# A change to a kernel

A Trainium2 kernel in Tile for eight cores. Each change is traced through the code before it is run; then its result is given, and at the end why.

## The inputs

From the reference program:

~~~python
D_MODEL = 1024
BATCH = 1
SEQ = 2048
DEPTH = 1
D_MIX = D_MODEL
D_CONV = D_MIX // 2
CONV_GROUPS = 8
CONV_WIDTH = 3
D_DELTA = D_MIX - D_CONV
DN_HEADS = 4
DN_HEAD_DIM = D_DELTA // DN_HEADS
DN_CONV_WIDTH = 4
DN_CHUNK = 64
N_GROUPS = 4
EXPERTS_PER_GROUP = 8
N_EXPERTS = N_GROUPS * EXPERTS_PER_GROUP
TOP_K = 2
D_EXPERT = D_MODEL // 4
MOE_BLOCK = 128
LN_EPS = 1e-5
RMS_EPS = 1e-6
DEEP_ALPHA = (2 * DEPTH) ** 0.25
DEEP_BETA = (8 * DEPTH) ** -0.25
IN_SPLITS = [D_CONV, D_CONV, D_CONV, 3 * D_DELTA, D_DELTA, DN_HEADS, DN_HEADS]
D_IN = sum(IN_SPLITS)
kernel_name = "hymba_conv_gdn_hiermoe_deepnorm_adaln"
_drawn_inputs = setup_float32
def setup_float32(seed: int = 0) -> dict:
    key = jax.random.key(0)
    ks = jax.random.split(key, 24)
    f32 = jnp.float32
    nrm = lambda k, shape, s: jax.random.normal(k, shape, f32) * s
    dt = jnp.exp(jax.random.uniform(ks[10], (DEPTH, DN_HEADS), f32, math.log(1e-3), math.log(1e-1)))
    return {
        "x": nrm(ks[0], (BATCH, SEQ, D_MODEL), 1.0),
        "c": nrm(ks[1], (BATCH, D_MODEL), 1.0),
        "w_ada": nrm(ks[2], (DEPTH, D_MODEL, 6 * D_MODEL), D_MODEL ** -0.5),
        "b_ada": nrm(ks[3], (DEPTH, 6 * D_MODEL), 0.01),
        "w_in": nrm(ks[4], (DEPTH, D_MODEL, D_IN), D_MODEL ** -0.5),
        "conv_w": nrm(ks[5], (DEPTH, CONV_WIDTH, D_CONV), CONV_WIDTH ** -0.5),
        "conv_norm_w": 1.0 + nrm(ks[6], (DEPTH, D_CONV), 0.01),
        "dn_conv_w": nrm(ks[7], (DEPTH, DN_CONV_WIDTH, 3 * D_DELTA), DN_CONV_WIDTH ** -0.5),
        "dn_A_log": jnp.log(jax.random.uniform(ks[8], (DEPTH, DN_HEADS), f32, 1.0, 16.0)),
        "dn_dt_bias": dt + jnp.log(-jnp.expm1(-dt)),
        "dn_norm_w": 1.0 + nrm(ks[9], (DEPTH, DN_HEAD_DIM), 0.01),
        "w_out": nrm(ks[11], (DEPTH, D_MIX, D_MODEL), D_MIX ** -0.5 * DEEP_BETA),
        "ln1_g": 1.0 + nrm(ks[12], (DEPTH, D_MODEL), 0.01),
        "ln1_b": nrm(ks[13], (DEPTH, D_MODEL), 0.01),
        "w_grp": nrm(ks[14], (DEPTH, D_MODEL, N_GROUPS), D_MODEL ** -0.5),
        "b_grp": nrm(ks[15], (DEPTH, N_GROUPS), 0.01),
        "w_exp": nrm(ks[16], (DEPTH, D_MODEL, N_EXPERTS), D_MODEL ** -0.5),
        "b_exp": nrm(ks[17], (DEPTH, N_EXPERTS), 0.01),
        "w_gate": nrm(ks[18], (DEPTH, N_EXPERTS, D_MODEL, D_EXPERT), D_MODEL ** -0.5),
        "w_up": nrm(ks[19], (DEPTH, N_EXPERTS, D_MODEL, D_EXPERT), D_MODEL ** -0.5),
        "w_down": nrm(ks[20], (DEPTH, N_EXPERTS, D_EXPERT, D_MODEL), D_EXPERT ** -0.5 * DEEP_BETA),
        "ln2_g": 1.0 + nrm(ks[21], (DEPTH, D_MODEL), 0.01),
        "ln2_b": nrm(ks[22], (DEPTH, D_MODEL), 0.01),
    }
def setup_float32(seed=0):
    import zlib
    import numpy as np
    out = dict(_drawn_inputs(seed))
    spreads = {}
    factors = {'b_ada': 3.171,
     'conv_norm_w': 8.0,
     'dn_norm_w': 8.0,
     'ln1_g': 3.837,
     'ln1_b': 3.66,
     'b_grp': 33.462,
     'b_exp': 8.0,
     'ln2_g': 30.684,
     'ln2_b': 31.103}
    for name, (base, spread) in spreads.items():
        noise = np.random.default_rng([zlib.crc32(name.encode()), seed]).standard_normal(out[name].shape)
        drawn = base * np.exp(spread * noise) if base else spread * noise
        out[name] = __import__('jax').numpy.asarray(drawn.astype(out[name].dtype))
    for name, factor in factors.items():
        out[name] = (out[name] * factor).astype(out[name].dtype)
    return out
def setup_inputs():
    return {k: jnp.asarray(v).astype(jnp.bfloat16) for k, v in setup_float32(0).items()}
~~~

## The kernel

This version passes the check below. Parts that the changes do not touch are left out, as marked.

~~~python
import numpy as np
from concourse import mybir
import concourse.bass as bass
from concourse.libnrt import CoreAddress, get_dma_mask_from_physical, logical_to_physical_core_id
F32, F16, BF, FR = mybir.dt.float32, mybir.dt.float16, mybir.dt.bfloat16, mybir.dt.float32r
ALU, ACT = mybir.AluOpType, mybir.ActivationFunctionType
G8 = [list(range(8))]
CAP = 48
ALPHA = 2.0 ** 0.25
LN_EPS, RMS_EPS = 1e-5, 1e-6
def input_shard_spec():
    return {}
def const_tables():
# ... lines 14 to 16 left out
    for lv in range(7):
        b = 1 << lv
# ... lines 19 to 23 left out
def kernel(tc, ins, outs):
# ... lines 25 to 30 left out
    V, S, G, T = nc.vector, nc.scalar, nc.gpsimd, nc.tensor
    def mm(o, l, r, start=True, stop=True):
        return T.matmul(o, l, r, start=start, stop=stop)
    def rsqrt(o, i, eps, tmp, scale=1.0):
        S.activation(tmp, i, ACT.Ln, bias=eps, scale=scale)
        S.activation(o, tmp, ACT.Exp, scale=-0.5)
    def silu(o, p, th, pc):
        V.tensor_scalar(pc, p, -40.0, None, ALU.max)
        S.activation(th, pc, ACT.Exp, scale=-1.0)
        S.activation(th, th, ACT.Ln, bias=1.0)
        S.activation(th, th, ACT.Exp, scale=-1.0)
        V.tensor_tensor(o, th, pc, ALU.mult)
    from contextlib import ExitStack
    top = ExitStack()
    with top:
        per = top.enter_context(tc.sbuf_pool(name="persist", bufs=1))
        S.preload_act_table_set("natural_log_exp_and_others")
        epst = per.tile([128, 3], F32, name="epst")
        V.memset(epst[:, 2:3], LN_EPS / ALPHA ** 2)
        V.memset(epst[:, 0:1], RMS_EPS)
        V.memset(epst[:, 1:2], LN_EPS)
        pid = nc.sync.partition_id()
        K16 = per.tile([128, 11 * 128 + CAP], F16, name="K16")
        K32 = per.tile([128, 256], F32, name="K32")
        ident, triu = K16[:, 0:128], K16[:, 128:256]
        blk64 = K16[:, 9 * 128:1280]
        ident32, triu32 = K32[:, 0:128], K32[:, 128:256]
        identb = per.tile([128, 128], BF, name="identb")
        ones32 = per.tile([128, 128], F32, name="ones32")
        onesb = per.tile([128, 128], FR, name="onesb")
        modT = per.tile([128, 8, 6], F32, name="modT")
        modT48 = modT[:].rearrange("p r i -> p (r i)")
        prm = per.tile([128, 128], F32, name="prm")
        prmB = per.tile([128, 37], F32, name="prmB")
        xt = per.tile([128, 2, 1024], BF, name="xt")
        wo16 = per.tile([128, 8, 1024], F16, name="wo16", tag="wo16")
# ... lines 67 to 77 stand in the diff
            browA = p1.tile([2, 128], BF, name="browA")
            browB = p1.tile([4, 128], BF, name="browB")
            wadaA = p1.tile([128, 8, 256], BF, name="wadaA", tag="hT")
            wadaB = p1.tile([128, 8, 512], BF, name="wadaB", tag="vkuw")
            xh = p1.tile([3, 1024], BF, name="xh", tag="Lm")
            wz = p1.tile([128, 8, 520], BF, name="wz")
            alog = p1.tile([128, 2, 4], BF, name="alog")
            hm = p1.tile([128, 1], F32, name="hm")
            nc.sync.dma_start(out=crow[:], in_=ins["c"][0].rearrange("(k p) -> k p", p=128))
            nc.sync.dma_start(out=K16[:, 0:256], in_=c16[:, 0:256])
            wav = ins["w_ada"][0].rearrange("(k p) n -> p k n", p=128)
            nc.sync.dma_start(out=wadaA[:], in_=wav[:, :, bass.ds(pid * 256, 256)])
            nc.sync.dma_start(out=browA[:], in_=ins["b_ada"][0, bass.ds(pid * 256, 256)].rearrange("(k p) -> k p", p=128))
            rows = 0
            prow_at = {}
            for nm, r in (("conv_w", 12), ("dn_conv_w", 48)):
                ap = ins[nm][0].rearrange("t (m p) -> (t m) p", p=128)
# ... lines 95 to 97 left out
            for c in range(2):
                nc.sync.dma_start(out=xt[:, c, :], in_=ins["x"][0, bass.ds(pid * 256 + c * 128, 128), :])
            nc.sync.dma_start(out=xh[:], in_=ins["x"][0, bass.ds((pid * 256 + 2045) % 2048, 3), :])
            nc.sync.dma_start(out=hm[:], in_=hmask[bass.ds(pid, 1), :].rearrange("o p -> p o"))
            wiv = ins["w_in"][0].rearrange("(k p) n -> p k n", p=128)
# ... lines 103 to 112 left out
            for i, nm in enumerate(("dn_A_log", "dn_dt_bias")):
                nc.sync.dma_start(out=alog[:, i, :], in_=ins[nm][0:1, :].to_broadcast([128, 4]))
            V.memset(ones32[:], 1.0)
            V.tensor_copy(onesb[:], ones32[:])
            V.tensor_copy(identb[:], ident)
# ... lines 118 to 122 left out
            silu(cs[:, 0], pc[:, 0:8], cs[:, 0], cs[:, 1])
            V.tensor_copy(cT[:], cs[:, 0])
            V.tensor_tensor(cl[:], cs[:, 0], cT[:], ALU.subtract)
            pm = ps()
            mm(pm[:, 0:2], browA[:], identb[0:2, 0:2], True, False)
            for kk in range(8):
                for i in range(2):
                    mm(pm[:, i:i + 1], wadaA[:, kk, i * 128:(i + 1) * 128], cT[:, kk:kk + 1], False, False)
                    mm(pm[:, i:i + 1], wadaA[:, kk, i * 128:(i + 1) * 128], cl[:, kk:kk + 1], False, kk == 7 and i == 1)
            mymod = p1.tile([128, 6], F32, name="mymod")
            modA = per.tile([128, 8, 2], F32, name="modA")
            modB = per.tile([128, 8, 4], F32, name="modB")
            V.tensor_copy(mymod[:, 0:2], pm[:, 0:2])
# ... lines 136 to 140 left out
            V.tensor_copy(modT48[:, 0:16], mA)
# ... lines 142 to 144 left out
            load_win(1536, 2048)
            nc.sync.dma_start(out=K32[:], in_=c32[:, :])
            nc.sync.dma_start(out=K16[:, 256:], in_=c16[:, 256:])
            for q, nm in enumerate(("ln1_g", "ln1_b", "ln2_g", "ln2_b")):
                nc.sync.dma_start(out=prowB[8 * q:8 * q + 8, :], in_=ins[nm][0].rearrange("(m p) -> m p", p=128))
            nc.sync.dma_start(out=prowB[32:36, :], in_=ins["conv_norm_w"][0].rearrange("(m p) -> m p", p=128))
            nc.sync.dma_start(out=prowB[36:37, :], in_=ins["dn_norm_w"][0].rearrange("(m p) -> m p", p=128))
            load_win(2560, 3072)
            nc.sync.dma_start(out=wadaB[:], in_=wav[:, :, bass.ds(2048 + pid * 512, 512)])
            nc.sync.dma_start(out=browB[:], in_=ins["b_ada"][0, bass.ds(2048 + pid * 512, 512)].rearrange("(k p) -> k p", p=128))
            load_win(512, 768)
# ... lines 156 to 161 stand in the diff
            mm(pp[:, 0:rows], prow[0:rows, :], identb[0:rows, 0:rows])
            V.tensor_copy(prm[:, 0:rows], pp[:, 0:rows])
            at = prow_at
            diag = p1.tile([128, 60, 128], BF, name="diag")
            for n in [12 + t * 12 + m for m in (4, 5, 6, 7, 0, 1, 2, 3, 8, 9, 10, 11) for t in range(4)] + list(range(12)):
                if n < 12 or (n - 12) % 12 >= 8:
                    G.tensor_scalar_mul(diag[:, n, :], identb[:], prm[:, n:n + 1])
                elif n % 2:
                    V.tensor_scalar(diag[:, n, :], identb[:], prm[:, n:n + 1], None, ALU.mult)
                else:
                    S.activation(diag[:, n, :], identb[:], ACT.Copy, scale=prm[:, n:n + 1])
            hT = p1.tile([128, 8, 260], F16, name="hT", tag="hT")
            s1p = p1.tile([128, 8], F32, name="s1p")
            V.tensor_scalar_add(s1p[:], modT48[:, 8:16], 1.0)
            pxh = ps(BF, 1024)
            for k in range(8):
                T.transpose(pxh[:, 4 * k:4 * k + 3], xh[:, k * 128:(k + 1) * 128], identb[0:3, 0:3])
            px = []
            for q in range(2):
                p = pf(BF, 1024)
                for k in range(4):
                    for c in range(2):
                        T.transpose(p[:, k * 256 + c * 128:k * 256 + c * 128 + 128], xt[:, c, (q * 4 + k) * 128:(q * 4 + k + 1) * 128], identb[:])
# ... lines 185 to 187 left out
            V.tensor_tensor(hh[:, :, 0:3], pxh_v, s1p[:].unsqueeze(2).to_broadcast([128, 8, 3]), ALU.mult)
            V.tensor_tensor(hh[:, :, 0:3], hh[:, :, 0:3], modT48[:, 0:8].unsqueeze(2).to_broadcast([128, 8, 3]), ALU.add)
            V.tensor_scalar_mul(hT[:, :, 1:4], hh[:, :, 0:3], hm[:, 0:1])
            for k in range(8):
                src = px[k // 4][:, (k % 4) * 256:(k % 4) * 256 + 256]
                if k % 3 == 2:
                    S.activation(hT[:, k, 4:260], src, ACT.Identity, bias=modT48[:, k:k + 1], scale=s1p[:, k:k + 1])
                else:
                    V.tensor_scalar(hT[:, k, 4:260], src, s1p[:, k:k + 1], modT48[:, k:k + 1], ALU.mult, ALU.add)
# ... lines 197 to 215 left out
            def gates1():
                V.tensor_copy(dtb[:], alog[:, 1, :])
                V.tensor_tensor(sa[:], ba[:, :, 4:8], dtb[:].unsqueeze(1).to_broadcast([128, 2, 4]), ALU.add)
# ... lines 219 to 224 left out
                V.scalar_tensor_tensor(sg[:], sg[:], -1.0, aexp[:].unsqueeze(1).to_broadcast([128, 2, 4]), ALU.mult, ALU.mult)
# ... lines 226 to 241 left out
            def decays(hp):
                pr = ps()
                dec = wk.tile([128, 2, 2, 128], F32, name="dec", tag="th")
                decT = wk.tile([128, 2, 2, 128], F32, name="decT", tag="th")
                for h2 in range(2):
                    h = hp * 2 + h2
                    for c in range(2):
                        mm(pr[:, (h2 * 2 + c) * 128:(h2 * 2 + c + 1) * 128], sg[:, c, h:h + 1].to_broadcast([128, 128]), triu32)
# ... lines 250 to 259 left out
                V.tensor_tensor(decT16[:, sl].rearrange("p h c t -> p (h c) t"), decT16[:, sl].rearrange("p h c t -> p (h c) t"),
                                triu.unsqueeze(1).to_broadcast([128, 4, 128]), ALU.mult)
# ... lines 262 to 265 left out
            def proj(col0, hp):
                raw = wk.tile([128, 2, 260], F16, name="raw", bufs=4)
                for i in range(2):
                    p = ps()
                    inproj(p[:, 0:259], col0 + (hp * 2 + i) * 128)
                    S.copy(raw[:, i, 1:260], p[:, 0:259])
                raws[col0, hp] = raw
            def taps(col0, dw0, dst, hp):
                raw = raws[col0, hp]
                pcv = ps()
                for i in range(2):
                    m = hp * 2 + i
                    for tap in range(4):
                        mm(pcv[:, i * 256:i * 256 + 256], diag[:, 12 + tap * 12 + dw0 + m, :], raw[:, i, 1 + tap:257 + tap], tap == 0, tap == 3)
                th = wk.tile([128, 512], F32, name="th", tag="th")
                pc = wk.tile([128, 512], F32, name="pc", tag="th")
                silu(dst[:, hp * 2:hp * 2 + 2].rearrange("p h t -> p (h t)"), pcv[:], th[:], pc[:])
            qT = p1.tile([128, 4, 256], F16, name="qT")
            kT = p1.tile([128, 4, 256], F16, name="kT")
            vT = p1.tile([128, 4, 256], F16, name="vT")
            def l2n(dst, hp, cst):
                f = dst[:, hp * 2:hp * 2 + 2].rearrange("p h t -> p (h t)")
                sq = wk.tile([128, 512], FR, name="sq")
                V.tensor_tensor(sq[:], f, f, ALU.mult)
                p = ps()
                mm(p[:], onesb[:], sq[:])
                rs = wk.tile([128, 512], F32, name="rs", tag="th")
                lt = wk.tile([128, 512], F32, name="lt", tag="th")
                rsqrt(rs[:], p[:], epst[:, 0:1], lt[:])
                V.scalar_tensor_tensor(f, f, cst, rs[:], ALU.mult, ALU.mult)
# ... lines 296 to 311 left out
            def prep_vk(hp):
                pv = ps(F16, 1024)
                for i in range(4):
                    h, c = hp * 2 + i // 2, i % 2
                    T.transpose(pv[:, i * 128:i * 128 + 128], vT[:, h, c * 128:c * 128 + 128], ident)
# ... lines 317 to 324 left out
            def prep_qk(hp):
                p = ps()
                for i in range(4):
                    h, c = hp * 2 + i // 2, i % 2
                    mm(p[:, i * 128:i * 128 + 128], kT[:, h, c * 128:c * 128 + 128], qT[:, h, c * 128:c * 128 + 128])
                V.tensor_tensor(qkT[:, hp * 4:hp * 4 + 4].rearrange("p a b -> p (a b)"), p[:], flat(decT16, hp), ALU.mult)
            wexp = [None] * 4
            zz = p1.tile([128, 4, 256], F32, name="zz")
            G2, B2 = per.tile([128, 8], F32, name="G2"), per.tile([128, 8], F32, name="B2")
            wrg = per.tile([128, 8, 36], F32, name="wrg")
            rbias = per.tile([128, 36], F32, name="rbias")
            def ginproj(o, col):
                w, q = wcol(col)
                for k in range(8):
                    mm(o, w[:, k, q:q + 128], hT[:, k, 1:260], k == 0, k == 7)
                    if k % 4 == 3:
                        yield
            def load_expert(j):
                wexp[j] = per.tile([128, 6144], BF, name=f"wexp{j}", tag=f"wt{j}")
# ... lines 344 to 360 stand in the diff
                pm = pf()
                mm(pm[:, 0:4], browB[:], identb[0:4, 0:4], True, False)
                for kk in range(8):
# ... lines 364 to 433 stand in the diff
                for k in range(8):
# ... lines 435 to 472 stand in the diff
                    next(fl, None)
            K0, Q0, V0 = 2048, 1536, 2560
            proj(K0, 0)
            proj(K0, 1)
            taps(K0, 4, kT, 0)
            taps(K0, 4, kT, 1)
            ba_mm()
            gates1()
            fill(4)
            l2n(kT, 0, 1.0)
            l2n(kT, 1, 1.0)
            gates2()
# ... lines 485 to 508 stand in the diff
                    if lv == 0:
                        Un = wk.tile([128, 4, 128], F16, name=f"U{hp}", bufs=2)
                        Tn = wk.tile([128, 4, 128], F16, name=f"T{hp}", bufs=2)
                        V.tensor_tensor(Un[:], pz[:].rearrange("p (a b) -> p a b", a=4), idb, ALU.add)
                        V.tensor_tensor(Tn[:], Lb[:], idb, ALU.add)
                        Tc[hp], Uc[hp] = Tn, Un
                    else:
                        Z = wk.tile([128, 4, 128], F16, name="Z", bufs=3)
                        S.copy(Z[:].rearrange("p a b -> p (a b)"), pz[:])
                        Zs.append(Z)
                if lv == 0:
                    later[0]()
                    continue
                fill(1)
                for hp in range(2):
                    Z = Zs[hp]
                    Un = wk.tile([128, 4, 128], F16, name=f"U{hp}", bufs=2)
                    Tn = wk.tile([128, 4, 128], F16, name=f"T{hp}", bufs=2) if lv < 6 else None
# ... lines 527 to 530 left out
                    if lv < 6:
# ... lines 532 to 537 left out
                        if hp:
                            S.copy(Tn[:].rearrange("p a b -> p (a b)"), pt[:])
# ... lines 540 to 542 left out
                later[lv]()
                fill(1)
            for hp in range(2):
                for q in range(2):
# ... lines 547 to 549 left out
                    (S.copy if q else V.tensor_copy)(uw[:, hp * 4 + q * 2:hp * 4 + q * 2 + 2].rearrange("p a b -> p (a b)"), p[:])
# ... lines 551 to 553 left out
            for hp in range(2):
# ... lines 555 to 560 left out
                for i in range(4):
# ... lines 562 to 566 left out
                    S.copy(Bm[:, u], b[:, o:o + 128])
                    if c == 0:
                        V.scalar_tensor_tensor(A0[:, h], ident, eend[:, c, h:h + 1], b[:, o + 128:o + 256], ALU.mult, ALU.subtract)
            ex = p1.tile([128, 4, 2, 192], F16, name="ex")
            exr = p1.tile([128, 8, 192], F16, name="exr")
            Ssc = p1.tile([128, 8, 64], F16, name="Ssc")
            Sin = p1.tile([128, 2, 4, 128], F16, name="Sin", tag="decT16")
            S0 = p1.tile([128, 8, 64], F16, name="S0")
            pA, pB = ps(), ps()
            for h in range(4):
                mm(pA[:, h * 128:h * 128 + 128], A0[:, h], AT[:, h * 2 + 1])
                o = pB[:, h * 128:h * 128 + 128]
                mm(o, AT[:, h * 2 + 1], Bm[:, h * 2], True, False)
                mm(o, ident, Bm[:, h * 2 + 1], False, True)
# ... lines 581 to 588 stand in the diff
            GT = p1.tile([128, 8, 128], F16, name="GT")
            qd = p1.tile([128, 4, 256], F16, name="qd", tag="Lm")
            V.tensor_tensor(qd[:], qT[:], erow[:], ALU.mult)
            for hp in range(2):
                p = ps()
                for i in range(4):
# ... lines 595 to 601 stand in the diff
                p = ps()
                mm(p[:, 0:64], exr[:, r, 0:128], Ssc[:, r])
                V.tensor_tensor(Ssc[:, r + 1], p[:, 0:64], exr[:, r, 128:192], ALU.add)
                fill(1)
            with tc.collective(replica_groups=G8, shared_outs=[S0[:]], sems=1) as cc:
                inc = cc.remote_dma_broadcast_einops(S0[:], Ssc[:], remote_sem=cc.sems[0], rearrange="R p S t -> S p R t")
                cc.wait_inc(cc.sems[0], inc, acquire=[S0[:]])
            fill(100)
            load_expert(2)
            load_expert(3)
            S.copy(Sin[:, 0].rearrange("p h t -> p (h t)"), S0[:].rearrange("p r t -> p (r t)"))
# ... lines 613 to 617 left out
            S.copy(Sin[:, 1].rearrange("p h t -> p (h t)"), p[:])
            ones128 = p1.tile([128, 128], FR, name="ones128")
            V.tensor_scalar_mul(ones128[:], ones32[:], 1.0 / 128.0)
            def o_out(hp):
# ... lines 622 to 628 left out
                sq = wk.tile([128, 512], FR, name="sq")
                S.activation(sq[:], po[:], ACT.Square)
                p = ps()
                mm(p[:], ones128[:], sq[:])
                rs = wk.tile([128, 512], F32, name="rs32", tag="th")
                lt = wk.tile([128, 512], F32, name="lt", tag="th")
                rsqrt(rs[:], p[:], epst[:, 0:1], lt[:])
                t1 = wk.tile([128, 512], F32, name="t1", tag="th")
                V.scalar_tensor_tensor(t1[:], po[:], prmB[:, 36:37], rs[:], ALU.mult, ALU.mult)
                V.tensor_tensor(yT[:, 4 + hp * 2:6 + hp * 2].rearrange("p h t -> p (h t)"), t1[:], zz[:, hp * 2:hp * 2 + 2].rearrange("p h t -> p (h t)"), ALU.mult)
            for hp in range(2):
                o_out(hp)
        moe(tc, nc, ins, out, per, mm, locals())
# ... lines 642 to 655 stand in the diff
            return psp.tile([128, 512], F32, name=f"pq{i}", tag=f"pq{i}", bufs=1)
        n16 = p1.tile([128, 2, 1024], F16, name="n16")
# ... lines 658 to 670 stand in the diff
            st = wk.tile([128, 2, 6], F32, name="st")
            for hf in range(2):
                V.bn_stats(st[:, hf], pm[hf][:])
            mv = wk.tile([128, 2], F32, name="mv")
            V.bn_aggr(mv[:], st[:].rearrange("p a b -> p (a b)"))
            rstd = wk.tile([128, 1], F32, name="rstd")
            rsqrt(rstd[:], mv[:, 1:2], epst[:, 2:3], rstd[:])
            nmr = wk.tile([128, 1], F32, name="nmr")
            V.scalar_tensor_tensor(nmr[:], mv[:, 0:1], -1.0, rstd[:], ALU.mult, ALU.mult)
            n32 = wk.tile([128, 1024], F32, name="n32", tag="t", bufs=2)
            V.tensor_scalar(n32[:, 0:512], pm[0][:], mv[:, 0:1], rstd[:, 0:1], ALU.subtract, ALU.mult)
            S.activation(n32[:, 512:1024], pm[1][:], ACT.Identity, bias=nmr[:, 0:1], scale=rstd[:, 0:1])
            nT = nTs[:, c]
            for q in range(2):
                pt = ps()
                for k in range(4):
                    T.transpose(pt[:, k * 128:k * 128 + 128], n32[:, (q * 4 + k) * 128:(q * 4 + k) * 128 + 128], ident32)
                (S.copy if q else V.tensor_copy)(nT[:, 4 * q:4 * q + 4].rearrange("p k t -> p (k t)"), pt[:])
            G.tensor_copy(n16[:, c], n32[:])
        plT = ps()
        for k in range(8):
            for c in range(2):
                mm(plT[0:36, c * 128:c * 128 + 128], wrg[:, k], nTs[:, c, k], k == 0 and c == 0, k == 7 and c == 1)
# ... lines 694 to 696 left out
        for c in range(2):
            T.transpose(pl[:, c * 36:c * 36 + 36], lT[:, c * 128:c * 128 + 128], ident32[0:36, 0:36])
        lo = p1.tile([128, 2, 36], F32, name="lo")
        V.tensor_tensor(lo[:], pl[:, 0:72].rearrange("p (c e) -> p c e", c=2), rbias[:].unsqueeze(1).to_broadcast([128, 2, 36]), ALU.add)
# ... lines 701 to 703 left out
        V.tensor_tensor(dg[:], lo[:, :, 0:4], gm[:].unsqueeze(2).to_broadcast([128, 2, 4]), ALU.subtract)
# ... lines 705 to 709 left out
        V.tensor_tensor(lm[:], lo[:, :, 4:36].rearrange("p c (g e) -> p c g e", g=4), pen[:].unsqueeze(3).to_broadcast([128, 2, 4, 8]), ALU.add)
# ... lines 711 to 714 left out
        V.tensor_tensor(msk[:], lmf, m8[:, :, 1:2].to_broadcast([128, 2, 32]), ALU.is_ge)
# ... lines 716 to 726 left out
        yra = per.tile([128, 2, IT, 1024], F16, name="yra", tag="wo16")
# ... lines 728 to 732 left out
        rowsb = p1.tile([128, 2, 1024], BF, name="rowsb")
# ... lines 734 to 736 left out
        def dispatch(j):
            V.tensor_tensor(OH[j], posv[:, :, j:j + 1].to_broadcast([128, 16, CAP]), iota.unsqueeze(1).to_broadcast([128, 16, CAP]), ALU.is_equal)
            sx = wk.tile([128, 8, 8, CAP], F16, name="sx")
            for k in range(8):
# ... lines 741 to 744 left out
                if k % 2:
                    S.activation(sx[:, :, k, :], pv, ACT.Identity, bias=B2[:, k:k + 1], scale=G2[:, k:k + 1])
                else:
                    V.tensor_scalar(sx[:, :, k, :], pv, G2[:, k:k + 1], B2[:, k:k + 1], ALU.mult, ALU.add)
# ... lines 749 to 751 left out
        def expert(j):
            hid = wk.tile([128, 2, IT, 8, 16], F16, name="hid")
            for f in range(2):
                pg, pu = ps(), ps()
                for k in range(8):
                    mm(pg[:, 0:NS], wexp[j][:, k * 256 + f * 128:k * 256 + f * 128 + 128], rx[j][:, :, k, :], k == 0, k == 7)
                for k in range(8):
                    mm(pu[:, 0:NS], wexp[j][:, 2048 + k * 256 + f * 128:2048 + k * 256 + f * 128 + 128], rx[j][:, :, k, :], k == 0, k == 7)
                th = wk.tile([128, NS], F32, name="th2")
                pcl = wk.tile([128, NS], F16, name="pcl")
                silu(th[:], pg[:, 0:NS], th[:], pcl[:])
                V.tensor_tensor(hid[:, f].rearrange("p i s a -> p s i a"), th[:].rearrange("p (s i a) -> p s i a", s=8, i=IT), pu[:, 0:NS].rearrange("p (s i a) -> p s i a", s=8, i=IT), ALU.mult)
            return hid
        def down(j, hid):
            ys = wk.tile([128, IT, 1024], F16, name="ys")
            for i in range(IT):
                for hf in range(2):
                    p = ps()
                    for f in range(2):
                        mm(p[:], hid[:, f, i].rearrange("p s a -> p (s a)"), wexp[j][:, 4096 + f * 1024 + hf * 512:4096 + f * 1024 + hf * 512 + 512], f == 0, f == 1)
                    (S.copy if hf else V.tensor_copy)(ys[:, i, hf * 512:hf * 512 + 512], p[:])
# ... lines 773 to 775 left out
        def gates():
# ... lines 777 to 785 left out
            V.tensor_tensor(de[:], lmf, m8[:, :, 0:1].to_broadcast([128, 2, 32]), ALU.subtract)
            S.activation(de[:], de[:], ACT.Exp)
            V.tensor_tensor(gts[:], msk[:], d2[:].unsqueeze(2).to_broadcast([128, 2, 32]), ALU.mult)
# ... lines 789 to 796 left out
        def ptgate(j):
            gtv = gts[:].rearrange("p c (s j) -> p (c s) j", j=4)
            GO = wk.tile([128, IT, 16, 16], F16, name="GO")
            for i in range(IT):
                G.tensor_tensor(GO[:, i], OH[j][:, :, i * 16:i * 16 + 16], gtv[:, :, j:j + 1].to_broadcast([128, 16, 16]), ALU.mult)
# ... lines 802 to 805 left out
            S.copy(PT[:, j].rearrange("p i t -> p (i t)"), pt[:, 0:IT * 256])
        def rows():
            vec = p1.tile([128, 5, 8], F16, name="vec")
            V.tensor_scalar_mul(vec[:, 0], prmB[:, 0:8], ALPHA)
            V.tensor_scalar_mul(vec[:, 1], prmB[:, 8:16], ALPHA)
            V.tensor_copy(vec[:, 2], modT48[:, 40:48])
            V.tensor_copy(vec[:, 3], prmB[:, 16:24])
            V.tensor_copy(vec[:, 4], prmB[:, 24:32])
            for j in range(5):
                for hf in range(2):
                    p = ps()
                    for k in range(4):
                        mm(p[:, k * 128:k * 128 + 128], vec[:, j, hf * 4 + k:hf * 4 + k + 1].to_broadcast([128, 128]), ident)
                    S.copy((rowt[:, j] if j < 3 else rowsb[:, j - 3])[:, hf * 512:hf * 512 + 512], p[:])
# ... lines 820 to 822 left out
        pacc = [pq(i) for i in range(4)]
        def combine(j, cs):
            for c in cs:
                for hf in range(2):
                    for i in range(IT):
                        mm(pacc[c * 2 + hf][:], PT[:, j, i, c * 128:c * 128 + 128], yr[j][:, i, hf * 512:hf * 512 + 512], j + i == 0, j == 3 and i == IT - 1)
# ... lines 829 to 848 left out
        with tc.If(nov > 0):
            hT2 = p1.tile([128, 8, 256], F16, name="hT2", tag="OH")
            for k in range(8):
                V.tensor_scalar(hT2[:, k].rearrange("p (c t) -> p c t", c=2), nTs[:, :, k, :], G2[:, k:k + 1], B2[:, k:k + 1], ALU.mult, ALU.add)
            with tc.For_i(0, 32, 1) as e:
# ... lines 854 to 860 left out
                for f in range(2):
# ... lines 862 to 866 left out
                    th = wk.tile([128, NS], F32, name="th2")
# ... lines 868 to 918 left out
~~~

## The check

Each version is built for the chip and then run in the instruction-level simulator with its race detector on. The run must end, and the outputs must be finite and agree with the reference within bounds. A version can fail by a data race, a semaphore race, a deadlock, NaN or inf, wrong values, a read of memory that it has not written, or a refusal by the build. The simulator fills memory that was never written with NaN and refuses most reads of bytes that still belong to an earlier tile. Tile gives a tile its slot at its first write; tiles of one tag take their slots in the order in which the code first writes them, while other ready work may be reordered; a deadlock over slots is found when the kernel is built.

## Change 1, to the kernel above

~~~diff
--- before.py
+++ after.py
@@ -67,11 +67,18 @@
         wt = [per.tile([128, 6144], BF, name=f"wt{g}", tag=f"wt{g}") for g in range(4)]
         wr = per.tile([128, 8, 36], BF, name="wr")
         yT = per.tile([128, 8, 256], F16, name="yT")
-        with tc.manual_schedule(engines={mybir.EngineType.SP, mybir.EngineType.PE}), tc.sbuf_pool(name="ph1", bufs=1) as p1, tc.sbuf_pool(name="wk", bufs=2) as wk, tc.psum_pool(name="ps", bufs=1) as psp:
+        psp = top.enter_context(tc.psum_pool(name="ps", bufs=1))
+        pmx = []
+        with tc.manual_schedule(engines={mybir.EngineType.SP, mybir.EngineType.PE, mybir.EngineType.Pool}), tc.sbuf_pool(name="ph1", bufs=1) as p1, tc.sbuf_pool(name="wk", bufs=2) as wk:
+            cnt = [0, 0, 5]
             def ps(dt=F32, n=512):
-                return psp.tile([128, n], dt, name="ps", tag="ps", bufs=5)
+                cnt[0] += 1
+                if cnt[0] % cnt[2] == 4:
+                    return psp.tile([128, n], dt, name="ps", tag="pq3", bufs=1)
+                return psp.tile([128, n], dt, name="ps", tag="ps", bufs=4)
             def pf(dt=F32, n=512):
-                return psp.tile([128, n], dt, name="pf", tag="pf", bufs=3)
+                cnt[1] += 1
+                return psp.tile([128, n], dt, name="pf", tag=f"pq{cnt[1] % 3}", bufs=1)
             prow = p1.tile([128, 128], BF, name="prow")
             prowB = p1.tile([37, 128], BF, name="prowB")
             crow = p1.tile([8, 128], BF, name="crow")
@@ -156,6 +163,9 @@
             load_win(768, 1024)
             load_win(1024, 1536)
             load_win(0, 512)
+            brb = p1.tile([1, 36], BF, name="brb")
+            nc.sync.dma_start(out=brb[:, 0:4], in_=ins["b_grp"][0:1, :])
+            nc.sync.dma_start(out=brb[:, 4:36], in_=ins["b_exp"][0:1, :])
             nc.sync.dma_start(out=wr[:, :, 0:4], in_=ins["w_grp"][0].rearrange("(k p) n -> p k n", p=128))
             nc.sync.dma_start(out=wr[:, :, 4:36], in_=ins["w_exp"][0].rearrange("(k p) n -> p k n", p=128))
             pp = ps()
@@ -344,17 +354,13 @@
                 for w, nm in enumerate(("w_gate", "w_up", "w_down")):
                     nc.sync.dma_start(out=wexp[j][:, w * 2048:w * 2048 + 2048].rearrange("p (k n) -> p k n", k=2 if w == 2 else 8),
                                       in_=ins[nm][0, bass.ds(pid * 4 + j, 1)].rearrange("o (k p) n -> p (o k) n", p=128))
-            def filler():
-                for m in range(2):
-                    pz = pf()
-                    yield from ginproj(pz[:, 0:259], 3072 + m * 128)
-                    th = wk.tile([128, 512], F32, name="thz")
-                    silu(zz[:, m, :], pz[:, 3:259], th[:, 0:256], th[:, 256:512])
-                for m in range(2, 4):
-                    pz = pf()
-                    yield from ginproj(pz[:, 0:259], 3072 + m * 128)
-                    th = wk.tile([128, 512], F32, name="thz")
-                    silu(zz[:, m, :], pz[:, 3:259], th[:, 0:256], th[:, 256:512])
+            y1s = {}
+            def zblock(m):
+                pz = pf()
+                yield from ginproj(pz[:, 0:259], 3072 + m * 128)
+                th = wk.tile([128, 512], F32, name="thz")
+                silu(zz[:, m, :], pz[:, 3:259], th[:, 0:256], th[:, 256:512])
+            def modB_send():
                 ppB = pf()
                 mm(ppB[:, 0:37], prowB[:], identb[0:37, 0:37])
                 V.tensor_copy(prmB[:], ppB[:, 0:37])
@@ -364,70 +370,37 @@
                     for i in range(4):
                         mm(pm[:, i:i + 1], wadaB[:, kk, i * 128:(i + 1) * 128], cT[:, kk:kk + 1], False, False)
                         mm(pm[:, i:i + 1], wadaB[:, kk, i * 128:(i + 1) * 128], cl[:, kk:kk + 1], False, kk == 7 and i == 3)
-                yield
                 V.tensor_copy(mymod[:, 2:6], pm[:, 0:4])
                 with tc.collective(replica_groups=G8, shared_outs=[modB[:]], sems=1) as cc:
                     inc = cc.remote_dma_broadcast_einops(modB[:], mymod[:, 2:6], remote_sem=cc.sems[0], repeat="R p f -> S p R f")
                     cc.wait_inc(cc.sems[0], inc, acquire=[modB[:]])
+            g1r = p1.tile([128, 1024], F32, name="g1r")
+            blkb = p1.tile([128, 128], FR, name="blkb")
+            wr32 = p1.tile([128, 8, 36], F32, name="wr32")
+            def modB_use():
                 V.tensor_copy(modT48[:, 16:48], mB)
+                g1v = per.tile([128, 8], F32, name="g1v")
+                V.tensor_scalar_mul(g1v[:], modT48[:, 16:24], 1.0 / ALPHA)
+                for hf in range(2):
+                    p = pf()
+                    for k in range(4):
+                        mm(p[:, k * 128:k * 128 + 128], g1v[:, hf * 4 + k:hf * 4 + k + 1].to_broadcast([128, 128]), ident32)
+                    S.copy(g1r[:, hf * 512:hf * 512 + 512], p[:])
+                    yield
                 lg, lb = prmB[:, 0:8], prmB[:, 8:16]
                 s2p = per.tile([128, 8], F32, name="s2p")
                 V.tensor_scalar_add(s2p[:], modT48[:, 32:40], 1.0)
                 V.tensor_tensor(G2[:], lg, s2p[:], ALU.mult)
                 V.tensor_tensor(B2[:], lb, s2p[:], ALU.mult)
                 V.tensor_tensor(B2[:], B2[:], modT48[:, 24:32], ALU.add)
-                yield
-                blkb = p1.tile([128, 128], FR, name="blkb")
                 V.tensor_copy(blkb[:], blk64)
-                for mp in (0,):
-                    y1 = wk.tile([128, 2, 256], F32, name="y1")
-                    for i in range(2):
-                        m = mp * 2 + i
-                        pC, pU = pf(), pf()
-                        yield from ginproj(pC[:, 0:259], 512 + m * 128)
-                        csb = wk.tile([128, 260], F32, name="csb")
-                        S.copy(csb[:, 1:260], pC[:, 0:259])
-                        yield from ginproj(pU[:, 0:259], 1024 + m * 128)
-                        tcu = wk.tile([128, 260], F16, name="tcu")
-                        V.tensor_tensor(tcu[:, 1:260], csb[:, 1:260], pU[:, 0:259], ALU.mult)
-                        pBg = pf()
-                        yield from ginproj(pBg[:, 0:259], m * 128)
-                        bsb = wk.tile([128, 256], F32, name="bsb")
-                        S.copy(bsb[:], pBg[:, 3:259])
-                        pcv = pf()
-                        for tap in range(3):
-                            mm(pcv[:, 0:256], diag[:, tap * 4 + m, :], tcu[:, 2 + tap:258 + tap], tap == 0, tap == 2)
-                        V.tensor_tensor(y1[:, i, :], bsb[:], pcv[:, 0:256], ALU.mult)
-                        yield
-                    sq = wk.tile([128, 512], FR, name="sq")
-                    y1f = y1[:].rearrange("p a b -> p (a b)")
-                    S.activation(sq[:], y1f, ACT.Square)
-                    p = pf()
-                    mm(p[:], blkb[:], sq[:])
-                    rs = wk.tile([128, 512], F32, name="rsc", tag="thz")
-                    lt = wk.tile([128, 512], F32, name="ltc", tag="thz")
-                    rsqrt(rs[:], p[:], epst[:, 0:1], lt[:])
-                    for i in range(2):
-                        m = mp * 2 + i
-                        V.scalar_tensor_tensor(yT[:, m, :], y1[:, i, :], prmB[:, 32 + m:33 + m], rs[:, i * 256:i * 256 + 256], ALU.mult, ALU.mult)
-                g1v = per.tile([128, 8], F32, name="g1v")
-                V.tensor_scalar_mul(g1v[:], modT48[:, 16:24], 1.0 / ALPHA)
-                g1r = p1.tile([128, 1024], F32, name="g1r")
-                for hf in range(2):
-                    p = pf()
-                    for k in range(4):
-                        mm(p[:, k * 128:k * 128 + 128], g1v[:, hf * 4 + k:hf * 4 + k + 1].to_broadcast([128, 128]), ident32)
-                    S.copy(g1r[:, hf * 512:hf * 512 + 512], p[:])
-                for k in range(8):
-                    w_out = wk.tile([128, 1024], BF, name="w_out")
-                    nc.sync.dma_start(out=w_out[:], in_=ins["w_out"][0, k * 128:k * 128 + 128])
-                    G.tensor_tensor(wo16[:, k], w_out[:], g1r[:], ALU.mult)
-                wr32 = p1.tile([128, 8, 36], F32, name="wr32")
+            def fold(k):
+                w_out = wk.tile([128, 1024], BF, name="w_out")
+                nc.sync.dma_start(out=w_out[:], in_=ins["w_out"][0, k * 128:k * 128 + 128])
+                G.tensor_tensor(wo16[:, k], w_out[:], g1r[:], ALU.mult)
+            def router_w():
                 V.tensor_copy(wr32[:], wr[:])
                 V.tensor_tensor(wrg[:], wr32[:], G2[:].unsqueeze(2).to_broadcast([128, 8, 36]), ALU.mult)
-                brb = p1.tile([1, 36], BF, name="brb")
-                nc.sync.dma_start(out=brb[:, 0:4], in_=ins["b_grp"][0:1, :])
-                nc.sync.dma_start(out=brb[:, 4:36], in_=ins["b_exp"][0:1, :])
                 br32 = p1.tile([1, 36], F32, name="br32")
                 V.tensor_copy(br32[:], brb[:])
                 pb = pf()
@@ -435,38 +408,74 @@
                     mm(pb[:, 0:36], B2[:, k:k + 1].to_broadcast([128, 128]), wr32[:, k], k == 0, False)
                 mm(pb[:, 0:36], ones32[0:1, :], br32[:], False, True)
                 V.tensor_copy(rbias[:], pb[:, 0:36])
+            def convblock(m):
+                i = m % 2
+                if i == 0:
+                    y1s[m // 2] = wk.tile([128, 2, 256], F32, name="y1")
+                y1 = y1s[m // 2]
+                pC, pU = pf(), pf()
+                yield from ginproj(pC[:, 0:259], 512 + m * 128)
+                csb = wk.tile([128, 260], F32, name="csb")
+                S.copy(csb[:, 1:260], pC[:, 0:259])
+                yield from ginproj(pU[:, 0:259], 1024 + m * 128)
+                tcu = wk.tile([128, 260], F16, name="tcu")
+                V.tensor_tensor(tcu[:, 1:260], csb[:, 1:260], pU[:, 0:259], ALU.mult)
+                pBg = pf()
+                yield from ginproj(pBg[:, 0:259], m * 128)
+                bsb = wk.tile([128, 256], F32, name="bsb")
+                S.copy(bsb[:], pBg[:, 3:259])
+                pcv = pf()
+                for tap in range(3):
+                    mm(pcv[:, 0:256], diag[:, tap * 4 + m, :], tcu[:, 2 + tap:258 + tap], tap == 0, tap == 2)
+                V.tensor_tensor(y1[:, i, :], bsb[:], pcv[:, 0:256], ALU.mult)
                 yield
-                for mp in (1,):
-                    y1 = wk.tile([128, 2, 256], F32, name="y1")
-                    for i in range(2):
-                        m = mp * 2 + i
-                        pC, pU = pf(), pf()
-                        yield from ginproj(pC[:, 0:259], 512 + m * 128)
-                        csb = wk.tile([128, 260], F32, name="csb")
-                        S.copy(csb[:, 1:260], pC[:, 0:259])
-                        yield from ginproj(pU[:, 0:259], 1024 + m * 128)
-                        tcu = wk.tile([128, 260], F16, name="tcu")
-                        V.tensor_tensor(tcu[:, 1:260], csb[:, 1:260], pU[:, 0:259], ALU.mult)
-                        pBg = pf()
-                        yield from ginproj(pBg[:, 0:259], m * 128)
-                        bsb = wk.tile([128, 256], F32, name="bsb")
-                        S.copy(bsb[:], pBg[:, 3:259])
-                        pcv = pf()
-                        for tap in range(3):
-                            mm(pcv[:, 0:256], diag[:, tap * 4 + m, :], tcu[:, 2 + tap:258 + tap], tap == 0, tap == 2)
-                        V.tensor_tensor(y1[:, i, :], bsb[:], pcv[:, 0:256], ALU.mult)
+            def convnorm(mp):
+                y1 = y1s[mp]
+                sq = wk.tile([128, 512], FR, name="sq")
+                y1f = y1[:].rearrange("p a b -> p (a b)")
+                S.activation(sq[:], y1f, ACT.Square)
+                p = pf()
+                mm(p[:], blkb[:], sq[:])
+                rs = wk.tile([128, 512], F32, name="rsc", tag="thz")
+                lt = wk.tile([128, 512], F32, name="ltc", tag="thz")
+                rsqrt(rs[:], p[:], epst[:, 0:1], lt[:])
+                for i in range(2):
+                    m = mp * 2 + i
+                    V.scalar_tensor_tensor(yT[:, m, :], y1[:, i, :], prmB[:, 32 + m:33 + m], rs[:, i * 256:i * 256 + 256], ALU.mult, ALU.mult)
+            def outproj_conv():
+                cnt[2] = 1
+                pmx.extend(psp.tile([128, 512], F32, name=f"pq{i}", tag=f"pq{i}", bufs=1) for i in range(4))
+                for c in range(2):
+                    for hf in range(2):
+                        mm(pmx[c * 2 + hf][:], identb[:], xt[:, c, hf * 512:hf * 512 + 512], True, False)
+                yield
+                for ks in ((0, 1), (2, 3)):
+                    for c in range(2):
+                        for k in ks:
+                            for hf in range(2):
+                                mm(pmx[c * 2 + hf][:], yT[:, k, c * 128:c * 128 + 128], wo16[:, k, hf * 512:hf * 512 + 512], False, False)
+                            yield
+            def filler():
+                yield from zblock(0)
+                yield from zblock(1)
+                modB_send()
+                yield
+                yield from zblock(2)
+                yield from zblock(3)
+                yield from modB_use()
+                ks = iter(range(8))
+                for m in range(4):
+                    for _ in convblock(m):
+                        k = next(ks, None)
+                        if k is not None:
+                            fold(k)
                         yield
-                    sq = wk.tile([128, 512], FR, name="sq")
-                    y1f = y1[:].rearrange("p a b -> p (a b)")
-                    S.activation(sq[:], y1f, ACT.Square)
-                    p = pf()
-                    mm(p[:], blkb[:], sq[:])
-                    rs = wk.tile([128, 512], F32, name="rsc", tag="thz")
-                    lt = wk.tile([128, 512], F32, name="ltc", tag="thz")
-                    rsqrt(rs[:], p[:], epst[:, 0:1], lt[:])
-                    for i in range(2):
-                        m = mp * 2 + i
-                        V.scalar_tensor_tensor(yT[:, m, :], y1[:, i, :], prmB[:, 32 + m:33 + m], rs[:, i * 256:i * 256 + 256], ALU.mult, ALU.mult)
+                    if m == 1:
+                        router_w()
+                        yield
+                    if m % 2:
+                        convnorm(m // 2)
+                yield from outproj_conv()
             fl = filler()
             def fill(n):
                 for _ in range(n):
@@ -485,24 +494,35 @@
             proj(Q0, 0)
             decays(0)
             kk(0)
+            fill(1)
             proj(Q0, 1)
             decays(1)
             kk(1)
             taps(Q0, 0, qT, 0)
             taps(Q0, 0, qT, 1)
             proj(V0, 0)
-            later = [lambda: proj(V0, 1), lambda: (taps(V0, 8, vT, 0), taps(V0, 8, vT, 1)), lambda: (l2n(qT, 0, 128.0 ** -0.5), l2n(qT, 1, 128.0 ** -0.5)),
+            load_expert(0)
+            later = [lambda: (proj(V0, 1), load_expert(1)), lambda: (taps(V0, 8, vT, 0), taps(V0, 8, vT, 1)), lambda: (l2n(qT, 0, 128.0 ** -0.5), l2n(qT, 1, 128.0 ** -0.5)),
                      lambda: fill(2), lambda: (prep_vk(0), prep_vk(1)), lambda: (prep_qk(0), prep_qk(1)), lambda: None]
             Tc = [None, None]
             Uc = [None, None]
             idb = ident.unsqueeze(1).to_broadcast([128, 4, 128])
-            for lv in range(7):
-                pzs, Zs = [], []
+            Lbs = {}
+            def mask_l(lv):
                 for hp in range(2):
                     Lb = wk.tile([128, 4, 128], F16, name="Lb", bufs=6)
                     mk = K16[:, (2 + lv) * 128:(3 + lv) * 128].unsqueeze(1).to_broadcast([128, 4, 128])
                     eng = V if lv < 2 else G
                     eng.tensor_tensor(Lb[:], u3(Lm, hp), mk, ALU.mult)
+                    Lbs[lv, hp] = Lb
+            mask_l(0)
+            mask_l(1)
+            for lv in range(7):
+                pzs, Zs = [], []
+                if lv < 5:
+                    mask_l(lv + 2)
+                for hp in range(2):
+                    Lb = Lbs[lv, hp]
                     pz = ps()
                     for i in range(4):
                         mm(pz[:, i * 128:i * 128 + 128], Lb[:, i], ident if lv == 0 else Uc[hp][:, i])
@@ -581,8 +601,6 @@
             V.tensor_copy(ex[:, :, 0, 0:128], pA[:].rearrange("p (h t) -> p h t", h=4))
             S.copy(ex[:, :, 1, 0:128], pA[:].rearrange("p (h t) -> p h t", h=4))
             V.tensor_copy(ex[:, :, :, 128:192], pB[:].rearrange("p (h a t) -> p h a t", h=4, a=2))
-            load_expert(0)
-            load_expert(1)
             with tc.collective(replica_groups=G8, shared_outs=[exr[:]], sems=1) as cc:
                 inc = cc.remote_dma_broadcast_einops(exr[:], ex[:].rearrange("p h a t -> p (h a) t"), remote_sem=cc.sems[0], rearrange="R p S t -> S p R t")
                 cc.wait_inc(cc.sems[0], inc, acquire=[exr[:]])
@@ -595,7 +613,7 @@
                     u = hp * 4 + i
                     mm(p[:, i * 128:i * 128 + 128], uw[:, u, 128:256], qkT[:, u, :])
                 V.tensor_tensor(GT[:, hp * 4:hp * 4 + 4].rearrange("p a b -> p (a b)"), qd[:, hp * 2:hp * 2 + 2].rearrange("p h t -> p (h t)"), p[:], ALU.subtract)
-            fill(8)
+            fill(10)
             V.memset(Ssc[:, 0], 0.0)
             V.tensor_copy(Ssc[:, 1], exr[:, 0, 128:192])
             for r in range(1, 7):
@@ -642,14 +660,14 @@
 def moe(tc, nc, ins, out, per, mm, E):
     V, S, G, T = nc.vector, nc.scalar, nc.gpsimd, nc.tensor
     yT, wo16, xt, prmB, modT48, rsqrt, silu, epst, ident, ident32, identb, ones32 = [E[n] for n in ("yT", "wo16", "xt", "prmB", "modT48", "rsqrt", "silu", "epst", "ident", "ident32", "identb", "ones32")]
-    G2, B2, wrg, rbias, wexp, K16 = [E[n] for n in ("G2", "B2", "wrg", "rbias", "wexp", "K16")]
+    G2, B2, wrg, rbias, wexp, K16, pmx, psp = [E[n] for n in ("G2", "B2", "wrg", "rbias", "wexp", "K16", "pmx", "psp")]
     iota = K16[:, 1280:1280 + CAP]
     ones16 = K16[:, 1280 + CAP:1408 + CAP]
     triu = K16[:, 128:256]
     IT = CAP // 16
     NS = 8 * CAP
     AX = mybir.AxisListType
-    with tc.manual_schedule(engines={mybir.EngineType.PE}), tc.sbuf_pool(name="m1", bufs=1) as p1, tc.sbuf_pool(name="mw", bufs=2) as wk, tc.psum_pool(name="pm", bufs=1) as psp:
+    with tc.manual_schedule(engines={mybir.EngineType.PE}), tc.sbuf_pool(name="m1", bufs=1) as p1, tc.sbuf_pool(name="mw", bufs=2) as wk:
         def ps(dt=F32, n=512):
             return psp.tile([128, n], dt, name="ps", tag="ps", bufs=4)
         def pq(i):
@@ -658,13 +676,10 @@
         nTs = p1.tile([128, 2, 8, 128], F32, name="nTs")
         gts = p1.tile([128, 2, 32], F32, name="gts")
         msk = p1.tile([128, 2, 32], F16, name="msk")
-        pmx = [pq(i) for i in range(4)]
         for c in range(2):
-            for k in range(8):
+            for k in range(4, 8):
                 for hf in range(2):
-                    mm(pmx[c * 2 + hf][:], yT[:, k, c * 128:c * 128 + 128], wo16[:, k, hf * 512:hf * 512 + 512], k == 0, False)
-            for hf in range(2):
-                mm(pmx[c * 2 + hf][:], identb[:], xt[:, c, hf * 512:hf * 512 + 512], False, True)
+                    mm(pmx[c * 2 + hf][:], yT[:, k, c * 128:c * 128 + 128], wo16[:, k, hf * 512:hf * 512 + 512], False, k == 7)
         n32s = []
         for c in range(2):
             pm = pmx[c * 2:c * 2 + 2]
~~~

### Trace

1. Hunks in order.
 - Pool hunk: `psp` moves to `top`, `pmx = []`, Pool joins the manual schedule, `ps()` uses tag `ps` (4) plus every fifth call `pq3`, and `pf()` cycles `pq0..pq2`.
 - `brb` and its two DMAs move before the `wr` loads.
 - Filler hunks: split into `zblock`, `modB_send`, `modB_use`, `fold`, `router_w`, `convblock`, `convnorm`, `outproj_conv`.
 - Main hunk: a new `fill(1)`, earlier `load_expert(0)` and `load_expert(1)`, and `mask_l` run two levels ahead on tag `Lb` (6).
 - `load_expert` calls removed before the `exr` collective; `fill(8)` becomes `fill(10)`.
 - moe: takes `pmx` and `psp` from `E`, has no own PSUM pool, accumulates only k=4..7, and drops the final `identb` matmul.

2. PSUM banks. Tags: `ps` 4 and `pq0..pq3` one each, 8 banks of 2 KiB. The largest tiles, `ps(F16, 1024)` and `pf(BF, 1024)`, are 2048 bytes, so one bank each. The chip has 8 banks per partition, and moe adds no second pool. It fits exactly.

3. Does `ps()` lose distance between reuses? Calls 1,2,3 take `ps`, call 4 `pq3`, call 5 `ps`; call 6 has `6 % 5 == 1` and is the fifth `ps` tile, so it needs the bank of an earlier `ps` tile. Call 9 reuses call 4's bank through `pq3`. Any five calls in a row have five banks between them, as with five buffers. The tags `pq0..pq2` are used by `pf` only until `outproj_conv`, so the three-deep rotation is kept too.

4. Can a `pf` tile be overwritten or block itself? In `convblock`, let pC take bank a, pU b, pBg c, and pcv a again. `S.copy(csb[:, 1:260], pC[:, 0:259])` precedes pcv in code order. Where the next block follows directly (conv0 to conv1, conv2 to conv3), its pC takes b, after pU was read into `tcu`. `modB_send` takes two, both read inside the function. Each old tile's last reader precedes the new tile's first write in code, so no slot cycle arises here.

5. Where does the filler stand at each call? Yields: `ginproj` gives 2, `zblock` 2, `convblock` 2+2+2+1=7. The sequence is z0 (1-2), z1 (3-4), the yield after `modB_send` (5), z2 and z3 (6-9), `modB_use` (10-11), conv0 (12-18), conv1 (19-25), router (26), conv2 (27-33), conv3 (34-40), `outproj_conv` 1+8 (41-49).
 Printed fills: 4, then 1, then two for each of lv=1..6 (12), then `lambda: fill(2)`, then 10, then 6 from `range(1, 7)`: 35 in all. So 36-49 run in `fill(100)`. Further calls in left-out lines would only shift this.

6. When `outproj_conv` takes the four `pq` tiles, could a `pq3` tile from `ps()` still have a reader later in the code? At `fill(100)` the last printed `ps` tile is the loop's `p`, read by `V.tensor_tensor(Ssc[:, r + 1], ...)` before its `fill(1)`. The last `pf` tile is `convnorm(1)`'s p, read by `rsqrt`. Then `cnt[2] = 1` makes `cnt[0] % 1` zero, never 4, so no later `ps()` asks for `pq3`. There is no later `pf()` either, because `filler` ends there. The held banks block nobody.

7. Four-deep `ps` afterwards: `o_out` keeps `po` live while `p` is taken, two live tiles in the printed lines. Four is enough for them.

8. The accumulation. Each `pmx` bank opens with `mm(pmx[c * 2 + hf][:], identb[:], xt[...], True, False)` over all 512 columns. Per the Trainium skill's PSUM page, a matmul with first_mm clears the written-bits of its bank and quadrants only, and later ones without it add where the bit is set. Each group owns a bank, and no other tile shares it until moe reads it.
 Then k=0,1 and 2,3 with `False, False`, and moe's `range(4, 8)` with stop at `k == 7`. k covers 0..7 once for each (c, hf), and the residual `xt` enters once. The sum is the old one in another order, still fp32 in PSUM. Operands are BF with BF, then F16 with F16. The value is right.

9. Are `yT[:, 0:4]` and `wo16[:, 0:4]` written first? `convnorm(0)` and `convnorm(1)` are run before `yield from outproj_conv()`. The `ks` iterator gives `fold` 0..6 over conv0's seven yields and 7 at conv1's first. All eight folds precede the matmuls. `g1r` is filled in both halves by `modB_use` before fold 0. `yT[:, 4:8]` comes from `o_out`, before moe. Every read has its writer earlier.

10. New scope of names. `blkb`, `g1r` and `wr32` are kernel locals. `blkb` is written in `modB_use` before `convnorm`; `wr32` is written in `router_w`, and its G2 and B2 come from `modB_use`. `prmB` is written in `modB_send`. `y1s[m // 2]` is created on even m and has two buffers, so two pairs coexist. `modB_send` has no `yield` left, so calling it plainly executes it. `pmx` and `psp` are kernel locals, hence in `locals()`. `brb` is loaded before `br32` copies it. Nothing dangles.

11. `Lb` ring. `mask_l(0)`, `mask_l(1)` and, at lv=0, `mask_l(2)` fill 6 slots. At lv=1, `mask_l(3)` needs lv=0's two slots, whose readers (`mm(pz...)` and `V.tensor_tensor(Tn[:], Lb[:], idb, ALU.add)`) stand in iteration 0. At lv=4, `mask_l(6)` replaces lv=3's. No future level's mask is evicted, and the mask column `(2 + lv)` still goes with its lv. `Lm` is last read at lv=4, before `qd` takes its tag. Lines between 527 and 542 are left out; the printed reads close the ring.

12. Early `load_expert`. Does wt0 still have readers after `load_expert(0)`? The column mapping is left out. The old code loaded experts 0 and 1 with conv columns still unprocessed, so wt0 and wt1 hold q/k/v columns at most. If wt0 held part of `proj(V0, 1)`, the SP write would wait for all accessors of the old tile. The projection needs no later SP transfer, since its weights were loaded before; so there is no cycle in either case. The `w_out` DMAs queue behind on SP and merely arrive later.

13. Pool in program order. Its printed work is the diag products, masks for lv≥2, and folds. A fold waits for `g1r` and its `w_out`; `w_out` with two buffers waits on the fold two back. All waits point to earlier code. Which engine carries the collectives is not printed; if Pool, each core sends `mymod` before `cc.wait_inc`, in the same order on all cores, so no core waits on an unsent message. `V.tensor_copy(modT48[:, 16:48], mB)` still follows the wait through `acquire=[modB[:]]`.

14. `wadaB` shares tag `vkuw`. It is read in `modB_send`, at the fifth step, before the level loop and `prep_vk` in `later[4]`. This closes.

15. SBUF: no new tag is printed; tiles moved within their own pools. Operand legality: the Pool instructions `fold` and `mask_l` touch SBUF only, as the PSUM page's ban on GpSimd requires.

16. Weighing. No printed line gives a fault. The riskiest new access is the `pmx` group opened in phase 1 on banks shared with `pf` and `ps`; `cnt[2] = 1` together with the earlier readers of `pq3` closes it. What remains is unseen lines and Pool's manual order around the collectives. The forecast is a pass.

Verdict before the run: it passes the check (chance of passing: 85 in 100).

### Result

The version passed the check.

## Why change 1 passed

A near version deadlocked:

~~~text
concourse.bass_interp.DeadlockException: Deadlock detected!
Tile ps_1657 (needed by I-1658, InstMatmult from kernel.py::33) is waiting for a slot of tag 'pq3' of pool 'ps' (bufs=1); all of that tag's slots are held by pq3_1595.
If the tiles on a line above must be live at the same time, raise bufs= for their tag or give some of them another tag.
Core 0, ins I-1659, InstMatmult from kernel.py::33 deadlocked waiting for instruction I-1658, InstMatmult from kernel.py::33 to start in instruction I-1659
Core 0, ins I-1660, InstMatmult from kernel.py::33 deadlocked waiting for instruction I-1659, InstMatmult from kernel.py::33 to start in instruction I-1660
[cut]
~~~

From that version to this one:

~~~diff
--- before.py
+++ after.py
@@ -444,6 +444,5 @@
                     V.scalar_tensor_tensor(yT[:, m, :], y1[:, i, :], prmB[:, 32 + m:33 + m], rs[:, i * 256:i * 256 + 256], ALU.mult, ALU.mult)
             def outproj_conv():
-                cnt[2] = 10 ** 9
-                cnt[0] = 0
+                cnt[2] = 1
                 pmx.extend(psp.tile([128, 512], F32, name=f"pq{i}", tag=f"pq{i}", bufs=1) for i in range(4))
                 for c in range(2):
~~~

The riskiest place is the hand-over of four PSUM banks. `pmx.extend(...)` in `outproj_conv` takes `pq0` to `pq3`, one buffer each, and holds them until `moe` adds k=4..7 and reads them. Meanwhile `ps()` still runs for the state and `o_out` tiles, and its `cnt[0] % cnt[2] == 4` branch asks for `pq3`. With `cnt[2] = 1` the remainder is always 0, so every later `ps()` takes tag `ps`. No printed `pf()` follows, and earlier tiles in those banks have their readers earlier in the code.

The near version set `cnt[2] = 10 ** 9` and `cnt[0] = 0`. The fourth later `ps()` call then gives 4, hence `pq3`. The message shows it: `ps_1657` waits for a slot of `pq3`, held by `pq3_1595`, the last `pmx` tile: ahead of `moe`, only `pmx.extend` names a tile `pq3`, while the tiles of `ps()` are named `ps`. That tile's remaining matmuls stand in `moe`, behind I-1658 in the code, and they need the `yT` that `o_out` writes; the slot cannot come free. The rule, one holder per `bufs=1` slot, is stated by the message; the arithmetic comes from the code.

The values hold too: each bank is opened once by the `identb` matmul, then gets k=0..3 and k=4..7.

The trace in hindsight. The forecast was right. Step 6 decided it: it asked whether any `ps()` could still want `pq3` after the banks were taken, and closed it with `cnt[2] = 1`, the line that stands in place of the near version's two. The recount agrees: 35 printed fills, 49 filler steps, eight folds before the matmuls, six `Lb` slots. Steps 5, 6, 7, 11, 12, 13 and 14 lean partly on left-out lines: further fills and tiles, `po`, the other `Lb` readers, the column map of `wt0`, the collectives' engine and the `vkuw` tile. The pass settles those doubts for the simulator alone; how a chip behaves is not run.

To carry over. When a change lets long-lived accumulators take over PSUM tags that a rotating allocator also hands out, evaluate the allocator's selection arithmetic for every call made while they are held, and check that none asks for a held single-buffer tag.
